# A change to a kernel

A Trainium2 kernel in raw Bass. Each change is traced through the code before it is run; then its result is given, and at the end why.

## The inputs

From the reference program:

~~~python
D_MODEL = 1024
BATCH = 1
SEQ = 1024
DEPTH = 1
CHUNK = 64
POOL_WIDTH = 1024
POOL_WINDOWS = (2, 4, 8, 16)
POOL_GROUPS = len(POOL_WINDOWS)
POOL_GROUP_WIDTH = POOL_WIDTH // POOL_GROUPS
HGRN_WIDTH = 1024
HGRN_EXPAND = 128
HGRN_HEADS = HGRN_WIDTH // HGRN_EXPAND
HGRN_HEAD_V = HGRN_WIDTH // HGRN_HEADS
MIX_WIDTH = POOL_WIDTH + HGRN_WIDTH
IN_WIDTH = 2 * POOL_WIDTH + 4 * HGRN_WIDTH
EPS = 1e-6
MIX_WIDTH_2 = D_MODEL
HEAD_DIM = 64
ATTN_WIDTH = MIX_WIDTH_2 // 2
ATTN_HEADS = ATTN_WIDTH // HEAD_DIM
SGU_WIDTH = MIX_WIDTH_2 - ATTN_WIDTH
SGU_GROUP_DIM = 64
SGU_GROUPS = SGU_WIDTH // SGU_GROUP_DIM
SGU_CHUNK = 128
DILATED_PATTERNS = ((128, 1), (512, 4), (2048, 16))
BLOCK_Q = 128
ROPE_THETA = 500000.0
ROT_DIM = HEAD_DIM // 4
ROT_HALF = ROT_DIM // 2
D_FF = ((8 * D_MODEL // 3 + 255) // 256) * 256
IN_PROJ_WIDTH = 3 * ATTN_WIDTH + 2 * SGU_WIDTH
RMS_EPS = 1e-6
LN_EPS = 1e-5
_drawn_inputs = setup_inputs
def setup_inputs(seed=0):
    out = dict(first_inputs(seed))
    for name, value in second_inputs(seed + 1).items():
        if name != "x":
            out[name + "_2"] = value
    return out
def setup_inputs(seed=0):
    import zlib
    import numpy as np
    out = dict(_drawn_inputs(seed))
    spreads = {}
    factors = {'ada_b': 3.178,
     'pool_scale': 12.975,
     'hgrn_norm_w': 10.055,
     'sgu_ln_gain_2': 6.401,
     'sgu_ln_bias_2': 35.819}
    for name, (base, spread) in spreads.items():
        noise = np.random.default_rng([zlib.crc32(name.encode()), seed]).standard_normal(out[name].shape)
        drawn = base * np.exp(spread * noise) if base else spread * noise
        out[name] = __import__('jax').numpy.asarray(drawn.astype(out[name].dtype))
    for name, factor in factors.items():
        out[name] = (out[name] * factor).astype(out[name].dtype)
    return out
~~~

## The kernel

This version passes the check below. Parts that the changes do not touch are left out, as marked.

~~~python
import math
from contextlib import ExitStack
import numpy as np
import concourse.bass as bass
import concourse.mybir as mybir
F32 = mybir.dt.float32
F32R = mybir.dt.float32r
I32 = mybir.dt.int32
ACT = mybir.ActivationFunctionType
ALU = mybir.AluOpType
AX = mybir.AxisListType
P = 128
D = 1024
S = 1024
KT = D // P
NT = S // P
HALF = 512
PAGE = 1024
HEADS = 8
SPANS = [64, 32, 16, 8, 4]
BASE = 4
NL = len(SPANS)
POOL_WINDOWS = (2, 4, 8, 16)
GROUPS = 4
# ... lines 25 to 34 left out
EPS = 1e-6
# ... lines 36 to 41 left out
NEG = -1e30
VEC = [("ada_b", 24), ("norm_pre_w", 8), ("pool_scale", 8), ("hgrn_lower_bounds", 8),
       ("hgrn_norm_w", 1), ("pre_mix_norm_2", 8), ("attn_out_norm_2", 4), ("sgu_out_norm_2", 4),
       ("pre_ffn_norm_2", 8), ("sgu_b_spatial_2", 8)]
VROW, VROWS = {}, 0
# ... lines 47 to 55 left out
RAW = 4
# ... lines 57 to 63 left out
BANK_OF = {name: b for b, name in enumerate(FIRST_PRODUCTS)}
# ... lines 65 to 88 left out
T_GROUPS = OJ // 2
# ... lines 90 to 92 left out
S0_BASE, SPAT_BASE, FREQ_BASE = 4 * T_GROUPS, 64 * T_GROUPS, 64 * T_GROUPS
# ... lines 94 to 114 left out
TASKS = 11
SPAN_TASK = [4, 5, 7, 8, 9]
SPAN_BANK = [6, 7, 6, 7, 6]
TASK_BASE, TASK_U, TASK_O, TASK_MS = 3, 6, 10, 11
C_U, C_G, C_Q, C_F, C_V, C_GH = 0, 8, 16, 24, 32, 40
IN2_BLOCKS = [0, 4, 1, 2, 3]
B_IQ, B_IK, B_IV, B_IU, B_IVS = [IN2_BLOCKS.index(_b) for _b in range(5)]
# ... lines 122 to 131 stand in the diff
def program(nc, ap):
    ctx = ExitStack()
    with ctx:
        def sb(name, shape, dt=F32):
            return ctx.enter_context(nc.sbuf_tensor(name, shape, dt))
        def sem(name):
            return ctx.enter_context(nc.semaphore(name))
        h_hi = sb("h_hi", [P, KT, S], F32R)
        h_hi_at = nc.sbuf_base - KT * S * 4
        h_lo = sb("h_lo", [P, KT, S], F32R)
        h_lo_at = nc.sbuf_base - KT * S * 4
        w_raw = sb("w_raw", [P, RAW, 1024])
        w_raw_at = nc.sbuf_base - RAW * 1024 * 4
        w_hi = sb("w_hi", [P, 2, 1024], F32R)
        w_hi_at = nc.sbuf_base - 2 * 1024 * 4
        w_lo = sb("w_lo", [P, 2, 1024], F32R)
        w_lo_at = nc.sbuf_base - 2 * 1024 * 4
        arena = sb("arena", [P, 27 * PAGE])
        arena_at = nc.sbuf_base - 27 * PAGE * 4
        ident = sb("ident", [P, P])
        ones = sb("ones", [P, P])
        cols = sb("cols", [P, VROWS])
        lvl_mask = sb("lvl_mask", [P, P + NL * 64], I32)
        st = sb("st", [P, 160])
        psum = ctx.enter_context(nc.psum_tensor("psum", [P, 8, HALF], F32))
        def rounded_pages(name, i, n):
            return nc.alloc_sbuf_tensor_at(name, [P, n * PAGE], F32R, offset=arena_at + i * PAGE * 4)
# ... lines 159 to 162 left out
        def page(i, n=1):
            return arena[:, i * PAGE:(i + n) * PAGE]
        def tiles(i, n=NT):
            return page(i, n).rearrange("p (t c) -> p t c", c=PAGE)
        def two_banks(slot):
            return psum[:, 2 * slot:2 * slot + 2, :].rearrange("p b n -> p (b n)")
        def half_bank(n, half):
            return 0 if n == 1 and half == 0 else 4
        def col(name, i=0, n=1):
            return cols[:, VROW[name] + i:VROW[name] + i + n]
        silu_c = st[:, 0:8]
        c_col = silu_c
        mod = st[:, 8:24]
        mul_a = st[:, 24:32]
        lb = st[:, 32:40]
        one_lb = st[:, 40:48]
        lb_tmp = st[:, 48:56]
        ss = st[:, 56:72]
        ms = st[:, 72:80]
        rstd = st[:, 80:88]
# ... lines 183 to 190 left out
        rstd_pair = [st[:, 152 + 4 * i:156 + 4 * i] for i in range(2)]
# ... lines 192 to 201 stand in the diff
        B_SIG, B_K, B_B, B_Q, B_QE, B_VT, B_V, B_KDT, B_KD, B_ATT = range(16, 26)
        B_SQ = 7
        B_S, B_D, B_K4, B_Q4 = 2, (3, 4, 5), 6, 1
        U_PAGES = [(16, 21), (17, 18)]
# ... lines 206 to 211 stand in the diff
        XR = tiles(0)
        XO = tiles(8)
# ... lines 214 to 217 left out
        spare_lo = nc.alloc_sbuf_tensor_at("spare_lo", [P, KT * S], F32, offset=h_lo_at).rearrange("p (k c) -> p k c", c=S)
# ... lines 219 to 228 left out
        for name, at in (("B22", w_hi_at), ("B21", w_lo_at)):
# ... lines 230 to 290 left out
        x_mid = [nc.dram_tensor(f"x_mid{i}", [NT, P, D], F32, kind="Internal").ap() for i in range(2)]
# ... lines 292 to 294 left out
        raw_in = [sem(f"raw_in{i}") for i in range(RAW)]
        w_rounded, w_ready, w_used = sem("w_rounded"), sem("w_ready"), sem("w_used")
# ... lines 297 to 310 stand in the diff
                                                    sem("lf_done"), sem("b_done"))
        eb_done, end_done, dk_done, ek_done, kdec_done, qe_done = (
            sem("eb_done"), sem("end_done"), sem("dk_done"), sem("ek_done"), sem("kdec_done"), sem("qe_done"))
        d_done, e_done, lvl_done, task_full = sem("d_done"), sem("e_done"), sem("lvl_done"), sem("task_full")
        d4_ref, d4_done, e4_done, kq4_done, base_done, att_zero = (
            sem("d4_ref"), sem("d4_done"), sem("e4_done"), sem("kq4_done"), sem("base_done"), sem("att_zero"))
# ... lines 317 to 319 left out
        pu_done, pgs_done, pg_done, win_step, pd_done, pm_full, pmix_done, pw_in, rc_in = (
            sem("pu_done"), sem("pgs_done"), sem("pg_done"), sem("win_step"), sem("pd_done"), sem("pm_full"),
            sem("pmix_done"), sem("pw_in"), sem("rc_in"))
# ... lines 323 to 325 left out
        in2_free, in2_full, lnrow_in, spat_in, bias_in, freq_in = (
# ... lines 327 to 339 left out
        silu_a_done, silu_b_done, act_a_done, act_b_done = (sem("silu_a_done"), sem("silu_b_done"), sem("act_a_done"),
# ... lines 341 to 357 stand in the diff
            q, turn = O_LANDED[name]
            s_, base = ob_in[q + (j // 4 if name != "B21" else 0)]
            return s_, base + (32 * turn if name != "B21" else 64)
# ... lines 361 to 363 left out
        w_in_fm, gate_fm, up_fm = fm(ap["w_in"]), fm(ap["w_gate_2"]), fm(ap["w_up_2"])
# ... lines 365 to 367 left out
        down_b = ap["w_down_2"][0].rearrange("(j e p) (n c) -> e n p j c", e=2, p=P, c=HALF)
# ... lines 369 to 380 stand in the diff
                src = src[0] if len(src.shape) > 2 else src
                if name == "sgu_b_spatial_2":
# ... lines 383 to 407 stand in the diff
                    load(s, slot_fm(s), w_in_fm[h + (C_F, C_GH, C_V, C_Q)[s]])
# ... lines 409 to 412 left out
            def store_t(h):
                sp.wait_ge(tw_done, 4 * h + 4)
# ... lines 415 to 422 stand in the diff
                load_head(h)
                store_t(h - 2)
                load_t(h - 1)
            load_head(T_GROUPS + 1, range(1))
            store_t(T_GROUPS - 1)
# ... lines 428 to 437 stand in the diff
                sp.dma_start(ob[name][:, j:j + 2, :], src[:, j:j + 2, :]).then_inc(ob_in[q][0], 16)
            sp.wait_ge(w_used, U_OUT)
# ... lines 440 to 566 left out
        def _(pool):
            unit_scale = ones[:].rearrange("p (a n) -> p a n", a=1).to_broadcast([P, KT, P])
            def split(u, s, landed, after, by_act=0):
                c = s % 2
                raw = w_raw[:, s, :]
                pool.wait_ge(raw_in[s], landed)
                if after is not None:
# ... lines 574 to 585 stand in the diff
                else:
# ... lines 587 to 737 left out
        def _(pe):
# ... lines 739 to 746 left out
            def fm_half(c, out, half):
                for k in range(KT):
                    mm = fm_k(c, out[:, half * HALF:(half + 1) * HALF], k, half)
                return mm
# ... lines 751 to 775 left out
            def transpose_half(n, half, ks, src=None):
                for k in ks:
                    i = T_BASE[n] + KT * (1 - half) + k
                    if i - T_BASE[n] >= 4:
                        taken(i - 3)
                    for a in range(4):
                        t = 4 * half + a
                        mm = pe.transpose(psum[:, half_bank(n, half) + k % 4, a * P:(a + 1) * P], (Y if src is None else src)[:, t, k * P:(k + 1) * P], ident[:])
                    mm.then_inc(tr_full, 1)
            def fm_half_staged(n, half, c, out, src=None):
                first = T_BASE[n] + KT * (1 - half)
                o = out[:, half * HALF:(half + 1) * HALF]
                for k in range(KT):
                    if k < 4:
                        transpose_half(n, half, [k + 4], src)
                    taken(first + k + 1)
                    mm = fm_k(c, o, k, half)
# ... lines 793 to 810 stand in the diff
                fm_unit(j % 2, out).then_inc(w_used, 1)
            def blocks128(x, i):
                return x[:, i * P:(i + 1) * P]
            def task_t0(h):
                pe.wait_ge(vt_done, h + 1)
                if not (type(h) is int and h == 0):
# ... lines 817 to 867 left out
            def head(h, z):
# ... lines 869 to 886 left out
                z(3, 0)
# ... lines 888 to 914 stand in the diff
                if half:
                    mm.then_inc(w_used, 1)
            head(0, lambda j, half: z_half(1, j, half))
            with pe.Fori(2, HEADS) as it:
# ... lines 919 to 927 left out
            def pool_mix(g):
                pe.wait_ge(pd_done, 2 * g + 2)
                pe.wait_ge(pw_in, 32)
                gr = G_ORDER[g]
                pw = page(PW[gr // 2])[:, (gr % 2) * HALF:(gr % 2 + 1) * HALF].rearrange("p (c d) -> p c d", c=2)
                for dt in range(2):
                    if g:
# ... lines 935 to 940 stand in the diff
                                           page(U_PAGES[g % 2][c])[:, half * HALF:(half + 1) * HALF],
                                           start=(c == 0), stop=(c == 1))
                    mm.then_inc(pm_full, 1)
            def pool_half(j, half):
                if half == 0:
                    pool_slot(0, j)
                    pe.wait_ge(w_ready, U_POOL + j + 1)
                mm = fm_half(j % 2, two_banks(j % 2), half)
                if half:
                    mm.then_inc(w_used, 1)
            head(HEADS - 1, pool_half)
            for g in range(1, GROUPS):
                for j in range(4):
# ... lines 954 to 959 stand in the diff
# ... lines 960 to 962 left out
                pe.matmul(o, ah[:, at], bh, start=(j == 0), stop=False)
                pe.matmul(o, ah[:, at], bl, start=False, stop=False)
                return pe.matmul(o, al[:, at], bh, start=False, stop=(j == OJ - 1))
# ... lines 966 to 1232 left out
        def _(act):
# ... lines 1234 to 1240 stand in the diff
            def root(m):
                act.wait_ge(ms_done, m + 1)
                A(ms, ms, ACT.Sqrt).then_inc(sqrt_done, 1)
            def take_hi(n, mul=None, order=range(KT)):
                for a, k in enumerate(order):
                    act.wait_ge(tr_full, T_BASE[n] + a + 1)
                    src = two_banks(T_SLOTS[n][a % len(T_SLOTS[n])])
                    if mul is None:
                        copy(h_hi[:, k, :], src).then_inc(hi_done, 1)
                    else:
                        A(h_hi[:, k, :], src, ACT.Identity, scale=mul(k)).then_inc(hi_done, 1)
            def take_hi_half(n, half, mul):
                for k in range(KT):
# ... lines 1254 to 1281 stand in the diff
                A(page(B_D[j % 3]), page(B_D[j % 3]), ACT.Exp).then_inc(e_done, 1)
            def base_exp(h):
                act.wait_ge(d4_done, h + 1)
                A(page(B_K4), page(B_Q4), ACT.Exp, scale=-1.0).then_inc(e4_done, 1)
                A(page(B_Q4), page(B_Q4), ACT.Exp).then_inc(e4_done, 1)
            def front(it, z0):
                act.wait_ge(w_used, z0 + 1)
# ... lines 1289 to 1291 left out
            def gate_sig(it):
                act.wait_ge(w_used, 4 * it + 2)
# ... lines 1294 to 1297 left out
            def decays(it):
                act.wait_ge(b_done, it + 1)
# ... lines 1300 to 1313 stand in the diff
                span_exp(h, 1)
                if not (type(h) is int and h == 0):
                    o_squares(h - 1)
                act.wait_ge(b_done, h + 1)
                A(qe, bB, ACT.Exp).then_inc(eb_done, 1)
            def take_vk(h):
                act.wait_ge(task_full, TASKS * h + 1)
# ... lines 1321 to 1326 left out
            def o_norm(h):
                act.wait_ge(task_full, TASKS * h + TASK_MS)
                A(page(B_SQ), two_banks(2), ACT.Ln, scale=1.0 / P, bias=EPS).then_inc(ln_done, 1)
                act.wait_ge(ln_done, h + 1)
                A(page(B_SQ), page(B_SQ), ACT.Exp, scale=-0.5).then_inc(rs_done, 1)
            def mix_slot(it):
# ... lines 1333 to 1341 stand in the diff
                begin(h)
                front(it, 4 * it)
                if not (type(it) is int and it == 1):
# ... lines 1345 to 1712 left out
        def _(dve):
            TT, TS, STT = dve.tensor_tensor, dve.tensor_scalar, dve.scalar_tensor_tensor
# ... lines 1715 to 1720 left out
            def stats(m, src, width, eps):
                mean_square(src, width, eps)
                invert(m)
            def take_lo(n, mul=None, order=range(KT)):
                for a, k in enumerate(order):
# ... lines 1726 to 1730 left out
                    else:
                        STT(h_lo[:, k, :], src, mul(k), hi, ALU.mult, ALU.subtract).then_inc(lo_done, 1)
            def take_lo_half(n, half, mul):
                for k in range(KT):
                    dve.wait_ge(hi_done, T_BASE[n] + KT * (1 - half) + k + 1)
                    at = h_hi[:, k, half * HALF:(half + 1) * HALF].bitcast(F32)
                    STT(h_lo[:, k, half * HALF:(half + 1) * HALF], psum[:, half_bank(n, half) + k % 4, :], mul(k), at,
# ... lines 1738 to 1748 stand in the diff
                dve.wait_ge(lb_step, 3)
# ... lines 1750 to 1795 stand in the diff
                dve.wait_ge(gsig_done, it + 1)
                m = arena[:, bass.ds((MIX + 8 + it) * PAGE, PAGE)]
                TT(m, m, two_banks(1), ALU.mult).then_inc(g_done, 1)
            def gate_f(it):
                dve.wait_ge(sig_done, it + 1)
                dve.wait_ge(lb_step, 5)
# ... lines 1802 to 1905 left out
            def back_3(h):
                dve.wait_ge(rs_done, h + 1)
                t1 = page(B_SQ)
                STT(t1, two_banks(3), col("hgrn_norm_w"), t1, ALU.mult, ALU.mult).then_inc(o1_done, 1)
                dve.wait_ge(o1_done, h + 1)
                dve.wait_ge(g_done, h + 1)
                m = arena[:, bass.ds((MIX + 8 + h) * PAGE, PAGE)]
# ... lines 1913 to 1922 stand in the diff
            def step(it):
                def next_f():
                    gate_f(it)
                    decay_sums(it)
                spans(it - 1, lambda: gate_g(it), next_f)
                decayed_keys(it)
            for it in range(1, HEADS):
# ... lines 1930 to 1939 left out
            def window(g, c):
# ... lines 1941 to 1943 left out
                for a in range(G_ORDER[g] + 1):
                    dst = page((S_A, S_B)[a % 2])
# ... lines 1946 to 1953 left out
                STT(u[:, w:S], src[:, w:S], 1.0 / w, u[:, w:S], ALU.mult, ALU.subtract).then_inc(pd_done, 1)
                dve.wait_ge(pd_done, 2 * g + c + 1)
            def pool_out(g):
                for dt in range(2):
                    dve.wait_ge(pm_full, 2 * g + dt + 1)
# ... lines 1959 to 1964 stand in the diff
            window(0, 0)
# ... lines 1966 to 1968 left out
            for g in range(1, GROUPS):
                for c in range(2):
# ... lines 1971 to 1976 stand in the diff
                    name = ("B11", "B21")[k // 4]
                    dve.wait_ge(hi_done, T_BASE[4] + k + 1)
                    STT(x_lo[name][:, k % 4, :], psum[:, 4 + k % 4, :], mul(k), x_hi[name][:, k % 4, :].bitcast(F32),
                        ALU.mult, ALU.subtract).then_inc(lo_done, 1)
# ... lines 1981 to 2533 left out
    bias = np.where(n > 0, np.log(np.maximum(n, 1)), NEG).astype(np.float32)
# ... lines 2535 to 2562 left out
~~~

## The check

Each version is built for the chip and then run in the instruction-level simulator with its race detector on. The run must end, and the outputs must be finite and agree with the reference within bounds. A version can fail by a data race, a semaphore race, a deadlock, NaN or inf, wrong values, a read of memory that it has not written, or a refusal by the build. The simulator fills memory that was never written with NaN and refuses most reads of bytes that still belong to an earlier tile.

## Change 1, to the kernel above

~~~diff
--- before.py
+++ after.py
@@ -122,10 +122,15 @@
 N_SGU, N_SGU_SQ, N_SGU_NORM = 8, 17, 28
 T_ORDER = [4, 5, 6, 7, 0, 1, 2, 3]
 PAIRS = [T_ORDER[2 * _r:2 * _r + 2] for _r in range(NT // 2)]
-M_NORM, M_LN, M_SGU, M_ATT = 0, 7, 8, 9
-M_RES = [1, 10, 16]
+M_NORM, M_LN, M_SGU, M_ATT = (0, 1), 8, 9, 10
+M_RES = [2, 11, 17]
 T_BASE = [0, 2 * KT, 4 * KT, 5 * KT, 6 * KT]
 T_END = 8 * KT
+X_BANKS = 7
+CHUNK_BUFS = 5
+GATE_PARTS = 2 * KT + 2
+def x_turn(half, k):
+    return KT * (1 - half) + k
 T_SLOTS = {2: [2, 3, 1]}
 Q_ORDER = [4, 5, 6, 7, 0, 1, 2, 3]
 Q_SLOT = {4: 2, 5: 0, 6: 1, 7: 2, 0: 3, 1: 2, 2: 3, 3: 2}
@@ -192,10 +197,12 @@
         den_ = page(26)[:, 0:AH * NT]
         X0 = 0
         ADA = 8
-        ACC = 17
-        GATE_W = [9, 10, 11, 12, 13, 14, 15, 24]
-        JUNK0, JUNK1 = 20, 21
-        ADAB = 22
+        ACC = 26
+        GATE_W = 25
+        VECS, SQUARES = 20, 21
+        WHOLE = [20, 21]
+        FIRST_HI, FIRST_LO = 22, 24
+        FIRST_RAW = 18
         GATE_ROW = 26
         NPOST = 25
         MIX = 0
@@ -206,6 +213,13 @@
         S_A, S_B = 22, 24
         PW = [23, 19]
         RC = 20
+        chunk_w = lambda c: page(ADA + 2 * (c % CHUNK_BUFS), 2).rearrange("p (k c) -> p k c", c=2 * P)
+        chunk_acc = lambda c: page(ACC)[:, 2 * P * (c % 4):2 * P * (c % 4 + 1)]
+        first_hi, first_lo = rounded_pages("first_hi", FIRST_HI, 2), rounded_pages("first_lo", FIRST_LO, 2)
+        first_hi, first_lo = [x.rearrange("p (u c) -> p u c", c=PAGE) for x in (first_hi, first_lo)]
+        first_raw = page(FIRST_RAW, 2).rearrange("p (u c) -> p u c", c=PAGE)
+        gate_part = [page(GATE_W)[:, h * HALF:(h + 1) * HALF] for h in range(2)]
+        acc_mm = psum[:, X_BANKS, P:P + 2 * KT]
         gate_row = page(GATE_ROW)
         mixp = [page(MIX + i) for i in range(16)]
         Y = tiles(16)
@@ -297,14 +311,13 @@
         c_in, const_in, vec_in, pos_in, row_in = sem("c_in"), sem("const_in"), sem("vec_in"), sem("pos_in"), sem("row_in")
         x_in = [sem(f"x_in{t}") for t in range(NT)]
         ada_in = [sem(f"ada_in{i}") for i in range(4)]
-        gate_in, gate_acc = sem("gate_in"), sem("gate_acc")
-        ones_set, vec_t, cols_done = sem("ones_set"), sem("vec_t"), sem("cols_done")
-        silu_done, ada_acc, mod_mm, mod_done = sem("silu_done"), sem("ada_acc"), sem("mod_mm"), sem("mod_done")
-        lb_step, lb_exp = sem("lb_step"), sem("lb_exp")
+        gate_in, gate_acc = [sem(f"gate_in{h}") for h in range(2)], sem("gate_acc")
+        ones_set, silu_done, ada_acc, mod_mm, mod_done = (sem("ones_set"), sem("silu_done"), sem("ada_acc"),
+                                                          sem("mod_mm"), sem("mod_done"))
+        lb_step = sem("lb_step")
         ss_done, ms_done, sqrt_done, rstd_done = sem("ss_done"), sem("ms_done"), sem("sqrt_done"), sem("rstd_done")
-        xn_done, tr_full, hi_done, lo_tmp, lo_done = (sem("xn_done"), sem("tr_full"), sem("hi_done"),
-                                                      sem("lo_tmp"), sem("lo_done"))
-        whole_done = sem("whole_done")
+        xn_done, tr_full, hi_done, lo_done = sem("xn_done"), sem("tr_full"), sem("hi_done"), sem("lo_done")
+        xt_dve, xt_act, first_ready = sem("xt_dve"), sem("xt_act"), sem("first_ready")
         sig_done, gsig_done, g_done, vt_done, q_done = (sem("sig_done"), sem("gsig_done"), sem("g_done"),
                                                         sem("vt_done"), sem("q_done"))
         f_done, k_done, fc_done, lf_done, b_done = (sem("f_done"), sem("k_done"), sem("fc_done"),
@@ -341,17 +354,21 @@
                                                             sem("act_b_done"))
         odd_sent, even_sent, as_done = sem("odd_sent"), sem("even_sent"), sem("as_done")
         a_in, a_ready = [sem(f"a_in{j}") for j in range(4)], sem("a_ready")
-        b_in = [(s_, 32) for s_ in ada_in] + [(bias_in, 16), (freq_in, FREQ_BASE + 16)]
+        b_in = [(s_, 64) for s_ in ada_in] + [(bias_in, 16), (freq_in, FREQ_BASE + 16)]
         b22_taken, t_sum, t_rounded = sem("b22_taken"), sem("t_sum"), sem("t_rounded")
         x_ready = {"T1": sem("t1_ready"), "T2": sem("t2_ready"), "T3": sem("t3_ready"), "T4": sem("t4_ready"),
                    "B22": sem("b22_ready")}
         ln2_done = sem("ln2_done")
         o_step, o_hi, oa_lo, ob_lo, o_ssum, o_tsum, o_sums, o_p1 = (yb_full, sp_hi, sp_lo, v_done, kd_done, pg_done, pd_done, gsig_done)
         tw_in, tw_done, tw_sent = spat_in, s0_done, freq_in
-        ob_in = [(c_in, 16), (const_in, 32), (vec_in, 16 * len(VEC)), (gate_in, 16 * KT), (rc_in, 16), (pw_in, 32), (pos_in, 16)]
+        ob_in = [(c_in, 16), (const_in, 32), (vec_in, 16 * len(VEC)), (gate_in[0], 16 * (KT + 1)), (rc_in, 16), (pw_in, 32), (pos_in, 16)]
         qb_in = {"B11": (c_in, 112), "B12": (const_in, 128), "B22": (rc_in, 48), "B21": (vec_in, 16 * len(VEC) + 64)}
         def landed_q(name):
             return qb_in[name][0], qb_in[name][1] + 16
+        def xt_taken(i):
+            k = i % KT
+            by_dve = (k % 2 == 0) == (i < KT)
+            return (xt_dve if by_dve else xt_act), 4 * (i // KT) + k // 2 + 1
         def raw_ready(k):
             return (lo_done if k % 2 else hi_done), T_BASE[3] + (2 if k in (4, 5) else 4 if k in (6, 7) else 6 if k < 2 else 8)
         def landed_b(name, j):
@@ -369,12 +386,25 @@
         @block.sync
         def _(sp):
             ada_v = ap["ada_w"][0].rearrange("(k p) n -> k p n", p=P)
-            def load_ada(k):
-                sp.dma_start(page(ADA + 2 * (k % 4), 2), ada_v[k][:, 0:2 * D]).then_inc(ada_in[k % 4], 16)
+            ada_c = ap["ada_w"][0].rearrange("(k p) (a f c) -> a f p k c", p=P, a=3, c=P)
+            def load_chunk(c):
+                for a in range(2):
+                    sp.dma_start(chunk_w(c)[:, :, a * P:(a + 1) * P], ada_c[a][c]).then_inc(ada_in[c % 4], 16)
+            def load_x0(t):
+                sp.dma_start(tiles(X0)[:, t, :], ap["x"][0, t * P:(t + 1) * P, :]).then_inc(x_in[t], 16)
+            def slot_fm(s):
+                return w_raw[:, s, :].rearrange("p (k c) -> p k c", c=P)
+            def slot_tm(s):
+                return w_raw[:, s, :].rearrange("p (k c) -> p k c", c=HALF)
+            def load(s, dst, src):
+                sp.dma_start(dst, src).then_inc(raw_in[s], 16)
             sp.dma_start(c_col, ap["c"].rearrange("a (k p) -> p (a k)", p=P), allow_slow_non_contiguous=True).then_inc(c_in, 16)
-            for k in range(4):
-                load_ada(k)
+            load_x0(4)
+            load_x0(6)
+            load_chunk(0)
             sp.dma_start(ident[:], ap["k_ident"]).then_inc(const_in, 16)
+            load_x0(0)
+            load_x0(2)
             for name, n in VEC:
                 r = VROW[name]
                 src = ap[name]
@@ -383,25 +413,18 @@
                     flat = src
                 else:
                     flat = src.rearrange("a (r c) -> (a r) c", c=P)
-                sp.dma_start(arena[r:r + n, JUNK0 * PAGE:JUNK0 * PAGE + P], flat).then_inc(vec_in, 16)
+                sp.dma_start(arena[r:r + n, VECS * PAGE:VECS * PAGE + P], flat).then_inc(vec_in, 16)
+            for s, c in enumerate((C_F, C_GH, C_V, C_Q)):
+                load(s, first_raw[:, s, :].rearrange("p (k c) -> p k c", c=P) if s < 2 else slot_fm(s), w_in_fm[c])
+            for c in range(1, KT):
+                if c >= CHUNK_BUFS:
+                    sp.wait_ge(ada_acc, KT * (c - CHUNK_BUFS + 1))
+                load_chunk(c)
+            for s in range(2):
+                sp.wait_ge(first_ready, 1)
+                load(s, slot_fm(s), w_in_fm[1 + (C_F, C_GH)[s]])
             sp.dma_start(lvl_mask[:], ap["k_level_mask"]).then_inc(const_in, 16)
-            for k in range(4, KT):
-                sp.wait_ge(ada_acc, k - 3)
-                load_ada(k)
-            def slot_fm(s):
-                return w_raw[:, s, :].rearrange("p (k c) -> p k c", c=P)
-            def slot_tm(s):
-                return w_raw[:, s, :].rearrange("p (k c) -> p k c", c=HALF)
-            def load(s, dst, src):
-                sp.dma_start(dst, src).then_inc(raw_in[s], 16)
-            for s, c in enumerate((C_F, C_GH, C_V, C_Q)):
-                load(s, slot_fm(s), w_in_fm[c])
             sp.dma_start(pos.bitcast(I32), ap["positions_2"][0].rearrange("(t p) -> p t", p=P), allow_slow_non_contiguous=True).then_inc(pos_in, 16)
-            sp.dma_start(arena[0:1, ADAB * PAGE:(ADAB + 1) * PAGE], ap["ada_b"][0:1, 2 * D:3 * D]).then_inc(row_in, 16)
-            sp.dma_start(page(NPOST), ap["norm_post_w"][0].partition_broadcast(P)).then_inc(row_in, 16)
-            sp.wait_ge(ada_acc, KT)
-            for k in range(KT):
-                sp.dma_start(page(GATE_W[k]), ada_v[k][:, 2 * D:3 * D]).then_inc(gate_in, 16)
             def load_head(h, slots=range(4)):
                 for s in slots:
                     sp.wait_ge(w_ready, 4 * h + s - 3)
@@ -415,8 +438,8 @@
                 for name in T_NAMES:
                     sp.dma_start(out_t[name][:, bass.ds(2 * h, 2), :], t_page[name]).then_inc(tw_sent, 16)
                 sp.wait_ge(tw_sent, 64 * h + 64)
-            load_head(1)
-            sp.wait_ge(gate_acc, KT)
+            load_head(1, range(2, 4))
+            sp.wait_ge(ada_acc, KT * KT)
             sp.wait_ge(tr_full, 2 * KT)
             load_t(0)
             with sp.Fori(2, T_GROUPS + 1) as h:
@@ -428,10 +451,25 @@
             load_head(T_GROUPS + 1, range(1, 4))
             with sp.Fori(T_GROUPS + 2, HEADS) as h:
                 load_head(h)
+            def load_gate(m):
+                k, h = m // 2, m % 2
+                if m >= 2:
+                    sp.wait_ge(gate_acc, m - 1)
+                if k < KT:
+                    sp.dma_start(gate_part[h], ada_v[k][:, 2 * D + h * HALF:2 * D + (h + 1) * HALF]).then_inc(gate_in[h], 16)
+                elif k == KT:
+                    sp.dma_start(gate_part[h][0:1, :], ap["ada_b"][0:1, 2 * D + h * HALF:2 * D + (h + 1) * HALF]).then_inc(gate_in[h], 16)
+                else:
+                    sp.dma_start(gate_part[h], ap["norm_post_w"][0, h * HALF:(h + 1) * HALF].partition_broadcast(P)).then_inc(row_in, 16)
+            gate_loads = {(2, 2): range(0, 2), (2, 3): range(2, 7), (3, 1): range(7, 12), (3, 2): range(12, 16), (3, 3): range(16, 20)}
             for i, g in enumerate(G_ORDER):
                 for s in range(4):
                     sp.wait_ge(w_ready, U_POOL + 4 * i + s - 3)
                     load(s, slot_fm(s), w_in_fm[2 * g + s // 2 + (C_U, C_G)[s % 2]])
+                    if (i, s) == (2, 2):
+                        sp.wait_ge(task_full, TASKS * (HEADS - 1) + TASK_O)
+                    for m in gate_loads.get((i, s), ()):
+                        load_gate(m)
             def load_out(name, j):
                 q = O_LANDED[name][0] + (j // 4 if name != "B21" else 0)
                 src = out_t[name] if name[0] == "T" else out_w[int(name[1] == "1")][int(name[2] == "2")]
@@ -574,12 +612,20 @@
                     pool.wait_ge(*after)
                 pool.tensor_tensor(w_hi[:, c, :].rearrange("p (a n) -> p a n", n=P), raw.rearrange("p (a n) -> p a n", n=P),
                                    unit_scale, ALU.mult).then_inc(w_rounded, 1)
-                pool.wait_ge(w_rounded, u + (1 - by_act))
+                pool.wait_ge(w_rounded, u + (2 * KT - 3 - by_act))
                 pool.tensor_tensor(w_lo[:, c, :], raw, w_hi[:, c, :].bitcast(F32), ALU.subtract).then_inc(w_ready, 1)
+            TT = pool.tensor_tensor
+            for s in range(4):
+                pool.wait_ge(raw_in[s], 16)
+            for k in range(KT):
+                at = slice(k * P, (k + 1) * P)
+                pool.wait_ge(w_rounded, 2 * k + 1)
+                x = TT(w_lo[:, :, at], first_raw[:, :, at], w_hi[:, :, at].bitcast(F32), ALU.subtract)
+                x.then_inc(first_ready, 1) if k < KT - 1 else x.then_inc(w_ready, 2)
+                pool.wait_ge(w_rounded, 2 * k + 2)
+                x = TT(first_lo[:, :, at], w_raw[:, 2:4, at], first_hi[:, :, at].bitcast(F32), ALU.subtract)
+                x.then_inc(first_ready, 1) if k < KT - 1 else x.then_inc(w_ready, 2)
             pool.wait_ge(ones_set, 1)
-            for s in range(4):
-                split(s, s, 16, None if s < 2 else (w_used, s - 1))
-            TT = pool.tensor_tensor
             def t_sum_ahead(i, name):
                 if name == "T3":
                     pool.wait_ge(tw_in, 64 * i)
@@ -793,18 +839,40 @@
                 return mm
             def ready(u):
                 pe.wait_ge(w_ready, u + 1)
+            x0 = tiles(X0)
+            def x_transposes(half):
+                for k in range(KT):
+                    i = x_turn(half, k)
+                    if i >= X_BANKS:
+                        pe.wait_ge(*xt_taken(i - X_BANKS))
+                    for a in range(4):
+                        t = 4 * half + a
+                        mm = pe.transpose(psum[:, i % X_BANKS, a * P:(a + 1) * P], x0[:, t, k * P:(k + 1) * P], ident[:])
+                    mm.then_inc(tr_full, 1)
+            def chunk_sums(c):
+                pe.wait_ge(ada_acc, KT * (c + 1))
+                for a in range(2):
+                    mm = pe.matmul(acc_mm[:, 2 * c + a:2 * c + a + 1], chunk_acc(c)[:, a * P:(a + 1) * P], ones[:, 0:1], start=True, stop=True)
+                mm.then_inc(mod_mm, 1)
+            def first_weights(u):
+                return [x[:, u % 2, :] for x in ((w_hi, w_lo) if u < 2 else (first_hi, first_lo))]
+            def first_k(u, half, k):
+                wh, wl = [x[:, k * P:(k + 1) * P] for x in first_weights(u)]
+                xh, xl = [x[:, k, half * HALF:(half + 1) * HALF] for x in (h_hi, h_lo)]
+                o = psum[:, 2 * u + half, :]
+                pe.matmul(o, wh, xh, start=(k == 0), stop=False)
+                pe.matmul(o, wh, xl, start=False, stop=False)
+                return pe.matmul(o, wl, xh, start=False, stop=(k == KT - 1))
+            pe.wait_ge(const_in, 16)
+            pe.wait_ge(xn_done, 4)
+            x_transposes(1)
             pe.wait_ge(vec_in, 16 * len(VEC))
-            pe.wait_ge(const_in, 32)
-            pe.transpose(psum[:, 1, 0:VROWS], arena[0:VROWS, JUNK0 * PAGE:JUNK0 * PAGE + P], ident[0:VROWS, 0:VROWS]).then_inc(vec_t, 1)
-            x0 = tiles(X0)
+            pe.transpose(psum[:, X_BANKS, 0:VROWS], arena[0:VROWS, VECS * PAGE:VECS * PAGE + P], ident[0:VROWS, 0:VROWS]).then_inc(mod_mm, 1)
+            pe.wait_ge(ones_set, 1)
+            chunk_sums(0)
             pe.wait_ge(xn_done, NT)
-            transpose_half(0, 1, range(4), x0)
-            pe.wait_ge(ada_acc, KT)
-            pe.wait_ge(ones_set, 1)
-            acc = page(ACC, 2)
-            for f in range(16):
-                mm = pe.matmul(psum[:, 0, f:f + 1], acc[:, f * P:(f + 1) * P], ones[:, 0:1], start=True, stop=True)
-            mm.then_inc(mod_mm, 1)
+            x_transposes(0)
+            chunk_sums(1)
             V, KD, ATTN, SST = page(B_V), page(B_KD), page(B_ATT), page(B_S)
             def z_unit(u, j, out):
                 pe.wait_ge(w_ready, u + 1)
@@ -888,27 +956,37 @@
                 task_span(h, 3)
                 z(3, 1)
                 task_span(h, 4)
-            pe.wait_ge(mod_done, 1)
-            ready(0)
-            fm_half_staged(0, 1, 0, two_banks(0), x0)
-            transpose_half(0, 0, range(4), x0)
-            ready(1)
-            fm_half(1, two_banks(1), 1)
-            fm_half_staged(0, 0, 0, two_banks(0), x0).then_inc(w_used, 1)
-            fm_half(1, two_banks(1), 0).then_inc(w_used, 1)
-            pe.wait_ge(sig_done, 1)
-            z_unit(2, 2, two_banks(0))
-            pe.wait_ge(gate_acc, KT)
-            pe.wait_ge(row_in, 32)
-            for n in range(2):
-                pe.matmul(psum[:, 6 + n, :], ones[:], page(GATE_W[0])[:, n * HALF:(n + 1) * HALF], start=True, stop=False)
-                mm = pe.matmul(psum[:, 6 + n, :], ones[0:1, :], arena[0:1, ADAB * PAGE + n * HALF:ADAB * PAGE + (n + 1) * HALF],
-                               start=False, stop=True)
-            mm.then_inc(mod_mm, 1)
-            pe.wait_ge(g_done, 1)
-            z_unit(3, 3, two_banks(1))
+            for i in range(2 * KT - X_BANKS, 2 * KT):
+                pe.wait_ge(*xt_taken(i))
+            for k in range(KT):
+                if k + 2 < KT:
+                    chunk_sums(k + 2)
+                if k < KT - 1:
+                    pe.wait_ge(first_ready, 2 * k + 2)
+                else:
+                    ready(3)
+                pe.wait_ge(hi_done, 2 * k + 2)
+                pe.wait_ge(lo_done, 2 * k + 2)
+                for u in range(3):
+                    for half in range(2):
+                        mm = first_k(u, half, k)
+                    if k == KT - 1:
+                        mm.then_inc(w_used, 1)
+                first_k(3, 0, k)
+            pe.wait_ge(mod_done, 2 * KT + 1)
+            for k in range(KT):
+                mm = first_k(3, 1, k)
+            mm.then_inc(w_used, 1)
+            def gate_rows():
+                pe.wait_ge(gate_acc, GATE_PARTS)
+                pe.wait_ge(pmix_done, 4)
+                for n in range(2):
+                    mm = pe.matmul(psum[:, 6 + n, :], ones[:], page(ACC)[:, n * HALF:(n + 1) * HALF], start=True, stop=True)
+                mm.then_inc(mod_mm, 1)
             def z_half(it, j, half):
                 if half == 0:
+                    if type(it) is int and j == 1:
+                        pe.wait_ge(g_done, 1)
                     pe.wait_ge((vt_done, q_done, sig_done, g_done)[j], it + j // 2)
                     pe.wait_ge(w_ready, 4 * it + (j + 1))
                 mm = fm_half(j % 2, two_banks(j % 2), half)
@@ -935,6 +1013,8 @@
                         pe.wait_ge(pmix_done, 2 * g + dt - 1)
                     else:
                         pe.wait_ge(o1_done if dt == 0 else ln_done, HEADS)
+                    if g == GROUPS - 2 and dt == 1:
+                        pe.wait_ge(mod_done, 2 * KT + 2)
                     for half in range(2):
                         for c in range(2):
                             mm = pe.matmul(psum[:, 4 + 2 * dt + half, :], pw[:, c, dt * P:(dt + 1) * P],
@@ -954,6 +1034,8 @@
                     pool_unit(g, j)
                     if g == 1 and j < 2:
                         (task_o, task_ms)[j](HEADS - 1)
+                    if g == GROUPS - 1 and j == 2:
+                        gate_rows()
                 pool_mix(g - 1)
             def out_tile(n, j, t):
                 at = slice(t * P, (t + 1) * P)
@@ -1234,7 +1316,7 @@
             A = act.activation
             def copy(out, in_):
                 return A(out, in_, ACT.Copy)
-            for t in range(NT):
+            for t in (5, 7, 1, 3):
                 act.dma_start(tiles(X0)[:, t, :], ap["x"][0, t * P:(t + 1) * P, :]).then_inc(x_in[t], 16)
             act.wait_ge(c_in, 16)
             A(silu_c, c_col, ACT.Silu).then_inc(silu_done, 1)
@@ -1254,28 +1336,54 @@
                     act.wait_ge(tr_full, T_BASE[n] + KT * (1 - half) + k + 1)
                     A(h_hi[:, k, half * HALF:(half + 1) * HALF], psum[:, half_bank(n, half) + k % 4, :], ACT.Identity,
                       scale=mul(k)).then_inc(hi_done, 1)
-            for t in range(NT):
+            def x_square(i, t):
                 act.wait_ge(x_in[t], 16)
-                if t:
-                    act.wait_ge(ss_done, t)
-                A(page(JUNK1), tiles(X0)[:, t, :], ACT.Square, accum_out=ss[:, t:t + 1]).then_inc(ss_done, 1)
-            root(M_NORM)
-            act.wait_ge(rstd_done, 1)
-            for t in T_ORDER:
+                if i:
+                    act.wait_ge(ss_done, i)
+                A(page(SQUARES), tiles(X0)[:, t, :], ACT.Square, accum_out=ss[:, t:t + 1]).then_inc(ss_done, 1)
+            def x_root(half):
+                act.wait_ge(ms_done, M_NORM[1 - half] + 1)
+                q = ms[:, 4 * half:4 * half + 4]
+                A(q, q, ACT.Sqrt).then_inc(sqrt_done, 1)
+            def xt_copy(half, k):
+                i = x_turn(half, k)
+                act.wait_ge(tr_full, i + 1)
+                copy(spare_lo[:, k, half * HALF:(half + 1) * HALF], psum[:, i % X_BANKS, :]).then_inc(xt_act, 1)
+            def first_round(k):
+                at = slice(k * P, (k + 1) * P)
+                copy(w_hi[:, :, at], first_raw[:, :, at]).then_inc(w_rounded, 1)
+                copy(first_hi[:, :, at], w_raw[:, 2:4, at]).then_inc(w_rounded, 1)
+            for i, t in enumerate((4, 5, 6, 7)):
+                x_square(i, t)
+            x_root(1)
+            for i, t in enumerate((0, 1, 2, 3)):
+                x_square(4 + i, t)
+            x_root(0)
+            for k in (1, 3):
+                xt_copy(1, k)
+            act.wait_ge(rstd_done, 2)
+            for t in (2, 3):
                 A(tiles(X0)[:, t, :], tiles(X0)[:, t, :], ACT.Identity, scale=rstd[:, t:t + 1]).then_inc(xn_done, 1)
+            for k in (5, 7):
+                xt_copy(1, k)
+            for k in (0, 2, 4, 6):
+                xt_copy(0, k)
+            for s in range(4):
+                act.wait_ge(raw_in[s], 16)
+            first_round(0)
+            first_round(1)
+            for k in range(KT):
+                act.wait_ge(mod_done, 2 * k + 3)
+                for half in (1, 0):
+                    act.wait_ge(*xt_taken(x_turn(half, k)))
+                A(h_hi[:, k, :], spare_lo[:, k, :], ACT.Identity, scale=mul_a[:, k:k + 1], bias=mod[:, k:k + 1]).then_inc(hi_done, 1)
+                if k >= 2:
+                    act.wait_ge(lo_done, 2 * k - 2)
+                A(page(WHOLE[k % 2]), spare_lo[:, k, :], ACT.Identity, scale=mul_a[:, k:k + 1], bias=mod[:, k:k + 1]).then_inc(hi_done, 1)
+                if k + 2 < KT:
+                    first_round(k + 2)
             act.wait_ge(lb_step, 1)
-            A(lb_tmp, lb_tmp, ACT.Exp).then_inc(lb_exp, 1)
-            act.wait_ge(mod_done, 2)
-            for half in (1, 0):
-                for k in range(KT):
-                    i = KT * (1 - half) + k
-                    act.wait_ge(tr_full, i + 1)
-                    src = psum[:, half_bank(0, half) + k % 4, :]
-                    A(h_hi[:, k, half * HALF:(half + 1) * HALF], src, ACT.Identity, scale=mul_a[:, k:k + 1], bias=mod[:, k:k + 1]).then_inc(hi_done, 1)
-                    if k % 2:
-                        if i >= 2:
-                            act.wait_ge(lo_done, i - 1)
-                        A(page(JUNK0)[:, HALF:D], src, ACT.Identity, scale=mul_a[:, k:k + 1], bias=mod[:, k:k + 1]).then_inc(whole_done, 1)
+            A(lb_tmp, lb_tmp, ACT.Exp).then_inc(silu_done, 1)
             bB, qe, vt = page(B_B), page(B_QE), page(B_VT)
             def span_exp(h, j):
                 act.wait_ge(d_done, NL * h + j + 1)
@@ -1300,14 +1408,14 @@
                 A(end_decay, bB.rearrange("p (c t) -> p c t", t=P)[:, :, P - 1], ACT.Exp).then_inc(end_done, 1)
                 act.wait_ge(dk_done, it + 1)
                 A(page(B_KDT), page(B_KDT), ACT.Exp).then_inc(ek_done, 1)
-            def take_q(it, z0):
+            def take_q(it, z0, slot=1):
                 act.wait_ge(w_used, z0 + 4)
                 if not (type(it) is int and it == 0):
                     act.wait_ge(lvl_done, NL * it)
-                copy(page(B_Q), two_banks(1)).then_inc(q_done, 1)
-            def take_v(it, z0):
+                copy(page(B_Q), two_banks(slot)).then_inc(q_done, 1)
+            def take_v(it, z0, slot=0):
                 act.wait_ge(w_used, z0 + 3)
-                copy(vt, two_banks(0)).then_inc(vt_done, 1)
+                copy(vt, two_banks(slot)).then_inc(vt_done, 1)
             def begin(h):
                 base_exp(h)
                 span_exp(h, 0)
@@ -1333,9 +1441,9 @@
                 return arena[:, bass.ds((MIX + 8 + it) * PAGE, PAGE)]
             front(0, 0)
             gate_sig(0)
-            take_v(0, 0)
+            take_v(0, 0, 2)
             log_f(0)
-            take_q(0, 0)
+            take_q(0, 0, 3)
             decays(0)
             def step(it):
                 h = it - 1
@@ -1738,11 +1846,12 @@
                         ALU.mult, ALU.subtract).then_inc(lo_done, 1)
             dve.memset(ones[:], 1.0).then_inc(ones_set, 1)
             def small_vectors():
-                dve.wait_ge(vec_t, 1)
-                dve.tensor_copy(cols[:], psum[:, 1, 0:VROWS]).then_inc(cols_done, 1)
-                dve.wait_ge(cols_done, 1)
+                dve.wait_ge(mod_mm, 1)
+                dve.tensor_copy(cols[:], psum[:, X_BANKS, 0:VROWS]).then_inc(mod_done, 1)
+                dve.wait_ge(mod_done, 1)
+            def lower_bounds():
                 TT(lb_tmp, col("hgrn_lower_bounds", 0, 8), col("hgrn_lower_bounds", 0, 8), ALU.subtract).then_inc(lb_step, 1)
-                dve.wait_ge(lb_exp, 1)
+                dve.wait_ge(silu_done, 2)
                 dve.reciprocal(lb, lb_tmp).then_inc(lb_step, 1)
                 dve.wait_ge(lb_step, 2)
                 TT(lb_tmp, lb_tmp, lb, ALU.mult).then_inc(lb_step, 1)
@@ -1750,46 +1859,61 @@
                 TT(lb, lb_tmp, lb_tmp, ALU.subtract).then_inc(lb_step, 1)
                 dve.wait_ge(lb_step, 4)
                 TS(one_lb, lb, -1.0, 1.0, ALU.mult, ALU.add).then_inc(lb_step, 1)
+            def x_stats(half):
+                dve.wait_ge(ss_done, 4 * (2 - half))
+                TS(ms[:, 4 * half:4 * half + 4], ss[:, 4 * half:4 * half + 4], 1.0 / D, EPS, ALU.mult, ALU.add).then_inc(ms_done, 1)
+            def x_rstd(half):
+                dve.wait_ge(sqrt_done, M_NORM[1 - half] + 1)
+                dve.reciprocal(rstd[:, 4 * half:4 * half + 4], ms[:, 4 * half:4 * half + 4]).then_inc(rstd_done, 1)
+                dve.wait_ge(rstd_done, M_NORM[1 - half] + 1)
+            def x_scale(t):
+                TS(tiles(X0)[:, t, :], tiles(X0)[:, t, :], rstd[:, t:t + 1], None, ALU.mult).then_inc(xn_done, 1)
+            def xt_copy(half, k):
+                i = x_turn(half, k)
+                dve.wait_ge(tr_full, i + 1)
+                dve.tensor_copy(spare_lo[:, k, half * HALF:(half + 1) * HALF], psum[:, i % X_BANKS, :]).then_inc(xt_dve, 1)
+            def chunk_sum(c):
+                dve.wait_ge(ada_in[c % 4], 32 * (c // 4 + 1))
+                w, acc = chunk_w(c), chunk_acc(c)
+                TS(acc, w[:, 0, :], silu_c[:, 0:1], None, ALU.mult).then_inc(ada_acc, 1)
+                for k in range(1, KT):
+                    dve.wait_ge(ada_acc, KT * c + k)
+                    STT(acc, w[:, k, :], silu_c[:, k:k + 1], acc, ALU.mult, ALU.add).then_inc(ada_acc, 1)
+            def chunk_shift(c):
+                dve.wait_ge(mod_mm, c + 2)
+                by_chunk = lambda x: x.rearrange("p (a k) -> p k a", a=2)[:, c, :]
+                TT(by_chunk(mod), acc_mm[:, 2 * c:2 * c + 2], by_chunk(col("ada_b", 0, 16)), ALU.add).then_inc(mod_done, 1)
+                dve.wait_ge(mod_done, 2 * c + 2)
+                STT(mul_a[:, c:c + 1], mod[:, 8 + c:9 + c], 1.0, col("norm_pre_w", c), ALU.add, ALU.mult).then_inc(mod_done, 1)
+            def low_part(k):
+                dve.wait_ge(hi_done, 2 * k + 2)
+                TT(h_lo[:, k, :], page(WHOLE[k % 2]), h_hi[:, k, :].bitcast(F32), ALU.subtract).then_inc(lo_done, 2)
+            x_stats(1)
+            x_rstd(1)
+            for t in (4, 5, 6, 7):
+                x_scale(t)
             dve.wait_ge(silu_done, 1)
-            acc = page(ACC, 2)
-            x0 = tiles(X0)
+            chunk_sum(0)
+            x_stats(0)
+            for k in (0, 2):
+                xt_copy(1, k)
+            x_rstd(0)
+            for t in (0, 1):
+                x_scale(t)
+            for k in (4, 6):
+                xt_copy(1, k)
+            small_vectors()
+            chunk_shift(0)
+            chunk_sum(1)
+            for k in (1, 3, 5, 7):
+                xt_copy(0, k)
             for k in range(KT):
-                if k == 4:
-                    dve.wait_ge(ss_done, NT)
-                    stats(M_NORM, ss[:, 0:8], D, EPS)
-                dve.wait_ge(ada_in[k % 4], 16 * (k // 4 + 1))
-                w = page(ADA + 2 * (k % 4), 2)
-                if k == 0:
-                    TS(acc, w, silu_c[:, 0:1], None, ALU.mult).then_inc(ada_acc, 1)
-                else:
-                    dve.wait_ge(ada_acc, k)
-                    STT(acc, w, silu_c[:, k:k + 1], acc, ALU.mult, ALU.add).then_inc(ada_acc, 1)
-            small_vectors()
-            dve.wait_ge(mod_mm, 1)
-            TT(mod, psum[:, 0, 0:16], col("ada_b", 0, 16), ALU.add).then_inc(mod_done, 1)
-            dve.wait_ge(mod_done, 1)
-            STT(mul_a, mod[:, 8:16], 1.0, col("norm_pre_w", 0, 8), ALU.add, ALU.mult).then_inc(mod_done, 1)
-            dve.wait_ge(mod_done, 2)
-            for half in (1, 0):
-                for k in range(KT):
-                    i = KT * (1 - half) + k
-                    dve.wait_ge(hi_done, i + 1)
-                    if k % 2:
-                        dve.wait_ge(whole_done, i // 2 + 1)
-                        x = page(JUNK0)[:, HALF:D]
-                    else:
-                        if i:
-                            dve.wait_ge(lo_done, i - 1)
-                        x = page(JUNK0)[:, 0:HALF]
-                        TS(x, psum[:, half_bank(0, half) + k % 4, :], mul_a[:, k:k + 1], mod[:, k:k + 1], ALU.mult, ALU.add).then_inc(lo_tmp, 1)
-                        dve.wait_ge(lo_tmp, i // 2 + 1)
-                    TT(h_lo[:, k, half * HALF:(half + 1) * HALF], x, h_hi[:, k, half * HALF:(half + 1) * HALF].bitcast(F32), ALU.subtract).then_inc(lo_done, 1)
-            gate_sum = page(GATE_W[0])
-            dve.wait_ge(gate_in, 16 * KT)
-            TS(gate_sum, gate_sum, silu_c[:, 0:1], None, ALU.mult).then_inc(gate_acc, 1)
-            for k in range(1, KT):
-                dve.wait_ge(gate_acc, k)
-                STT(gate_sum, page(GATE_W[k]), silu_c[:, k:k + 1], gate_sum, ALU.mult, ALU.add).then_inc(gate_acc, 1)
+                if k + 2 < KT:
+                    chunk_sum(k + 2)
+                if k + 1 < KT:
+                    chunk_shift(k + 1)
+                low_part(k)
+            lower_bounds()
             sig, kk_, bb, qq, qe = page(B_SIG), page(B_K), page(B_B), page(B_Q), page(B_QE)
             b_chunks = bb.rearrange("p (c t) -> p c t", t=P)
             def gate_g(it):
@@ -1913,10 +2037,6 @@
                 TT(m, m, t1, ALU.mult).then_inc(o_done, 1)
             gate_f(0)
             gate_g(0)
-            dve.wait_ge(mod_mm, 2)
-            dve.wait_ge(row_in, 32)
-            TT(gate_row, two_banks(3), page(NPOST), ALU.mult).then_inc(mod_done, 1)
-            dve.wait_ge(mod_done, 3)
             dve.memset(page(B_ATT), 0.0).then_inc(att_zero, 1)
             decay_sums(0)
             decayed_keys(0)
@@ -1959,6 +2079,23 @@
                     dve.wait_ge(pg_done, 2 * g + dt + 1)
                     m = mixp[2 * G_ORDER[g] + dt]
                     STT(m, two_banks(2 + dt), col("pool_scale", 2 * G_ORDER[g] + dt), m, ALU.mult, ALU.mult).then_inc(pmix_done, 1)
+            def gate_sum(m):
+                k, h = m // 2, m % 2
+                acc = page(ACC)[:, h * HALF:(h + 1) * HALF]
+                dve.wait_ge(gate_in[h], 16 * (k + 1))
+                if k:
+                    dve.wait_ge(gate_acc, m - 1)
+                if k == 0:
+                    TS(acc, gate_part[h], silu_c[:, 0:1], None, ALU.mult).then_inc(gate_acc, 1)
+                elif k < KT:
+                    STT(acc, gate_part[h], silu_c[:, k:k + 1], acc, ALU.mult, ALU.add).then_inc(gate_acc, 1)
+                else:
+                    TT(acc[0:1, :], acc[0:1, :], gate_part[h][0:1, :], ALU.add).then_inc(gate_acc, 1)
+            def gate_rows():
+                dve.wait_ge(mod_mm, KT + 2)
+                dve.wait_ge(row_in, 32)
+                TT(gate_row, two_banks(3), page(NPOST), ALU.mult).then_inc(mod_done, 1)
+            gate_sums = {(1, 1): range(0, 5), (2, 0): range(5, 10), (2, 1): range(10, 14), (3, 0): range(14, 18)}
             h = HEADS - 1
             spans(h, lambda: pool_gate(0, 0), lambda: pool_gate(0, 1))
             dve.wait_ge(task_full, TASKS * h + TASK_O)
@@ -1971,6 +2108,10 @@
                     window(g, c)
                     if g > 1 or c:
                         pool_gate(g, c)
+                    for m in gate_sums.get((g, c), ()):
+                        gate_sum(m)
+                if g == GROUPS - 1:
+                    gate_rows()
                 pool_out(g - 1)
             def take_b11(mul, ks):
                 for k in ks:
~~~

### Trace

1. The diff in order.
- Constants: `M_NORM` pair, `X_BANKS = 7`, `CHUNK_BUFS = 5`, `GATE_PARTS = 18`.
- Pages: ACC and GATE_ROW 26, GATE_W 25, VECS/SQUARES/WHOLE 20-21, first_raw 18-19, first_hi 22-23, first_lo 24-25; `acc_mm` in bank 7.
- Semaphores: `gate_in` pair, `xt_dve`, `xt_act`, `first_ready`; `b_in` 64, `ob_in` 144.
- SP: `load_chunk` on `ada_in[c % 4]`, x loads split with ACT, weights into first_raw and w_raw, `load_gate` in the pool loop.
- Pool: first four splits by k slices, with a new `w_rounded` offset.
- PE: x transposes in banks 0-6, `chunk_sums`, `first_k`, `gate_rows`, new waits in `z_half` and `pool_mix`.
- ACT: squares, `xt_copy`, `first_round`, modulated writes, `take_v`/`take_q` slots 2 and 3.
- DVE: per-chunk sums, `low_part`, `lower_bounds`, `gate_sum`, `gate_rows`.

2. Totals first. `ada_in[i]` receives chunks i and i+4, two DMAs each: 4*16 = 64, as in `b_in`. `gate_in[0]` receives m = 0,2..16: nine loads, 144 = 16*(KT+1). `hi_done` and `lo_done` each reach 16 = `T_BASE[1]`. `mod_done` is 1 + 16 = 17, then 18. `mod_mm` is 1 + 8 = 9, then 10 = KT+2. `w_rounded` is 16 after the first four units, and split(4) makes 17 = 4 + 13. The totals agree.

3. x transposes. Turns i = 0..15 use bank i%7, and from i = 7 PE waits on `xt_taken(i-7)`. Turn 0 is DVE count 1, turn 1 is ACT count 1, turn 8 (k=0, second pass) is ACT count 5, and turn 9 is DVE count 5. The copies are issued in that order (DVE 0,2,4,6 then 1,3,5,7; ACT the opposite). Before writing banks 0-6 again, PE waits for turns 9..15. `spare_lo` shares h_lo's bytes; `low_part(k)` waits for `hi_done` 2k+2, after both ACT reads of column k. This closes.

4. Chunk buffers. `load_chunk(c)` fills pages 8+2*(c%5). Chunk 0 uses 8-9 and chunk 4 uses 16-17. Chunk 5 reuses 8-9 after `sp.wait_ge(ada_acc, 8)`, when chunk 0 is summed. The bytes are not reused early.

5. Do the semaphores follow the buffers? There are five buffers but four semaphores: `.then_inc(ada_in[c % 4], 16)`. DVE's first consumer waits `dve.wait_ge(ada_in[0], 32)`. Chunk 0 contributes 16+16 to `ada_in[0]`, and chunk 4 contributes 16+16 to the same one. What keeps chunk 4 behind DVE's wait? SP issues chunk 0, ident, x tiles 0 and 2, the vectors and four weight loads, then `for c in range(1, KT)` with a wait only `if c >= CHUNK_BUFS`. For c = 1,2,3,4 there is no wait. No SP wait at all precedes chunk 4 in the printed SP sequence.

6. Test by values. Four DMAs can be in flight on `ada_in[0]`: chunk 0 a=0, chunk 0 a=1, chunk 4 a=0 and chunk 4 a=1. The Trainium skill's DMA page says each DMA's 16 comes from engines that finish independently, that completion is not FIFO per issuing engine, and that with two DMAs in flight on one semaphore a threshold can be met by the later one's increments. So 32 can consist of chunk 0's a=0 plus parts of the others, with chunk 0 not fully landed. `TS(acc, w[:, 0, :], silu_c[:, 0:1], ...)` would then read bytes still being written. Transfers issued between them do not order them.

7. The same for c = 5. SP waits for `ada_acc` 8 (chunk 0 summed), then issues chunk 5 on `ada_in[1]`. DVE's wait for chunk 1 is `ada_in[1] >= 32`, in `chunk_sum(1)`, which comes after `chunk_sum(0)`, x_stats and several copies. Nothing orders chunk 5 after that wait. Chunks 6 and 7 have the same gap against chunks 2 and 3. The removed code had `sp.wait_ge(ada_acc, k - 3)` from k = 4, so each semaphore was reused only after its earlier wait had passed. The finding stands.

8. Other shared semaphores. `const_in`: PE waits for 16 while lvl_mask adds the next 16. SP issues lvl_mask after `first_ready` 1, which needs ACT's `first_round`, which follows ACT's waits on `tr_full`, which follow PE's wait. That is ordered. `raw_in[0]` and `raw_in[1]` are reloaded after `first_ready` 1, behind Pool's and ACT's waits for 16. Ordered. The removed PE wait `const_in` 32 may have protected lvl_mask; its readers are left out.

9. Gate loads. m=2 waits for `gate_acc` 1, m=18 for 17, m=19 for 18; each part is free and, up to m=17, its semaphore already waited on. SP at (2,3) needs sum 4, run by DVE at (1,1), whose loads 0..4 are issued by then. At (3,1) m=11 needs 10 sums, reached at DVE (2,0). At (3,2) m=15 needs 14, from (2,1). At (3,3) m=17 needs 16, from (3,0). PE `gate_rows` after j=2 needs 18 sums and `pmix_done` 4, reached without unit j=3. No cycle appears. Banks 6-7 are guarded for pool_mix(2), dt=1 by `mod_done` 18.

10. Page 25. `first_weights(3)` reads first_lo[:, 1], which is page 25, and B_ATT is also 25 (the last of range(16, 26)). DVE runs `gate_f(0)`, `gate_g(0)`, then `dve.memset(page(B_ATT), 0.0)`. Printed waits are `lb_step` 5, and `sig_done` and `gsig_done`, which rest on `w_used` 1 and 2. PE reads page 25 in `first_k(3, 1, k)` after `w_used` 3, up to `w_used` 4. The removed `mod_mm` 2 wait stood before this memset. No printed line orders the memset after unit 3, so this is a likely data race; part of gate_f is left out.

11. Slots after the first head. V is taken from banks 4-5 and Q from 6-7. `z_half(1,0)` waits for `vt_done` 1, behind ACT's sigmoid of slot 0; `z_half(1,1)` waits for `q_done` 1 and `g_done` 1, so slot 1 is free. This closes.

12. Ranking. The chunk semaphore fault is met first, at DVE's first `chunk_sum`, and exists on every schedule because no wait separates chunk 0's and chunk 4's increments. The page 25 overlap comes much later and partly rests on unseen lines. The forecast is that the race detector reports a semaphore race on `ada_in`; a data race report is the nearest alternative.

Verdict before the run: it fails with a semaphore race (chance of passing: 5 in 100).

### Result

The version failed with a semaphore race.

~~~text
SemaphoreRace: DVE (I-10384) waits for semaphore $120 ada_in0 >= 32, which can be met by SP (I-76) (incremented it to 16), SP (I-77) (incremented it to 32) and also by SP (I-101) (incremented it to 48), SP (I-102) (incremented it to 64): on hardware the wait may pass after either.
~~~

## Trying a fix

Steps 5 to 7: SP I-76 and I-77 are chunk 0's loads, I-101 and I-102 chunk 4's, all on `ada_in0`. Each buffer needs its own semaphore. Step 10's page 25 memset likewise needs `w_used` 4, and step 8's `lvl_mask` likely needs `const_in` 32.

~~~diff
--- before.py
+++ after.py
@@ -311,5 +311,5 @@
         c_in, const_in, vec_in, pos_in, row_in = sem("c_in"), sem("const_in"), sem("vec_in"), sem("pos_in"), sem("row_in")
         x_in = [sem(f"x_in{t}") for t in range(NT)]
-        ada_in = [sem(f"ada_in{i}") for i in range(4)]
+        ada_in = [sem(f"ada_in{i}") for i in range(CHUNK_BUFS)]
         gate_in, gate_acc = [sem(f"gate_in{h}") for h in range(2)], sem("gate_acc")
         ones_set, silu_done, ada_acc, mod_mm, mod_done = (sem("ones_set"), sem("silu_done"), sem("ada_acc"),
@@ -355,5 +355,5 @@
         odd_sent, even_sent, as_done = sem("odd_sent"), sem("even_sent"), sem("as_done")
         a_in, a_ready = [sem(f"a_in{j}") for j in range(4)], sem("a_ready")
-        b_in = [(s_, 64) for s_ in ada_in] + [(bias_in, 16), (freq_in, FREQ_BASE + 16)]
+        b_in = [(s_, 64) for s_ in ada_in[:3]] + [(ada_in[3], 32), (bias_in, 16), (freq_in, FREQ_BASE + 16)]
         b22_taken, t_sum, t_rounded = sem("b22_taken"), sem("t_sum"), sem("t_rounded")
         x_ready = {"T1": sem("t1_ready"), "T2": sem("t2_ready"), "T3": sem("t3_ready"), "T4": sem("t4_ready"),
@@ -390,5 +390,5 @@
             def load_chunk(c):
                 for a in range(2):
-                    sp.dma_start(chunk_w(c)[:, :, a * P:(a + 1) * P], ada_c[a][c]).then_inc(ada_in[c % 4], 16)
+                    sp.dma_start(chunk_w(c)[:, :, a * P:(a + 1) * P], ada_c[a][c]).then_inc(ada_in[c % CHUNK_BUFS], 16)
             def load_x0(t):
                 sp.dma_start(tiles(X0)[:, t, :], ap["x"][0, t * P:(t + 1) * P, :]).then_inc(x_in[t], 16)
@@ -1874,5 +1874,5 @@
                 dve.tensor_copy(spare_lo[:, k, half * HALF:(half + 1) * HALF], psum[:, i % X_BANKS, :]).then_inc(xt_dve, 1)
             def chunk_sum(c):
-                dve.wait_ge(ada_in[c % 4], 32 * (c // 4 + 1))
+                dve.wait_ge(ada_in[c % CHUNK_BUFS], 32 * (c // CHUNK_BUFS + 1))
                 w, acc = chunk_w(c), chunk_acc(c)
                 TS(acc, w[:, 0, :], silu_c[:, 0:1], None, ALU.mult).then_inc(ada_acc, 1)
@@ -2038,4 +2038,6 @@
             gate_f(0)
             gate_g(0)
+            dve.wait_ge(w_used, 4)
+            dve.wait_ge(const_in, 32)
             dve.memset(page(B_ATT), 0.0).then_inc(att_zero, 1)
             decay_sums(0)
~~~

Chunks 5, 6 and 7 now reuse the semaphores of chunks 0, 1 and 2 only after the matching sums. Totals are 64, 64, 64, 32 and 32, so `b_in` starts its fourth entry at 32. The two DVE waits need nothing that DVE does later. The remaining risks are a left-out user of `ada_in` and a further race that the first report hid; both weigh less than the closed fault. Chance of passing: 73 in 100.

The patched version failed with a data race.

~~~text
PsumBankConflict: PSUM bank conflict (core 0): DVE READ(psum) and the earlier PE WRITE(psum) both use PSUM bank 7, partitions 0-31, and nothing orders them: the earlier instruction is PE instruction #35 and engine DVE is only synchronized with PE instructions through #33. Two engines may not access one 2048-byte PSUM bank within the same 32-partition quadrant at the same time, reads included and whether or not their bytes overlap (here partitions 0-127 on PE and 0-127 on DVE): the bank is one single-ported RAM per partition and the hardware does not arbitrate. On trn2 the NEFF runs to completion and NRT reports TRAINIUM_NC_ERROR_TYPE_PSUM_COLLISION (NRT_EXEC_COMPLETED_WITH_ERR, code 1004), a colliding read can return corrupted data and a colliding Activation or DVE write is mostly dropped; measured for every pairing of a PE write, an Activation read or write and a DVE read or write in one block, clean across quadrants and across banks. Order the two with a semaphore wait, or put them on different banks. (neuron-cc's scheduler fences such pairs, in a pass concourse does not run; Tile 
~~~

### A second try, on top of the first

The `ada_in0` race is gone, and a fault it hid shows; the message is cut after "Tile". DVE reads bank 7 while PE instruction #35 may write it, and is synchronized only through #33. By count, `x_transposes(1)` and the vector transpose come first, then the two matmuls of `chunk_sums(0)`, likely #34 and #35. `small_vectors` copies bank 7 after `mod_mm` 1, while `chunk_sums(0)` waits only for `ones_set` and `ada_acc`. Change 1 put `acc_mm` in that bank; disjoint columns do not help. Likewise `chunk_sums(c)` can meet the `acc_mm` read of `chunk_shift(c - 1)`. PE must wait for each read: `mod_done` 1 is the copy, and 2c is that shift's add. One wait in `chunk_sums` covers all eight chunks; unit 3 already waits for 17.

~~~diff
--- before.py
+++ after.py
@@ -852,4 +852,5 @@
             def chunk_sums(c):
                 pe.wait_ge(ada_acc, KT * (c + 1))
+                pe.wait_ge(mod_done, max(1, 2 * c))
                 for a in range(2):
                     mm = pe.matmul(acc_mm[:, 2 * c + a:2 * c + a + 1], chunk_acc(c)[:, a * P:(a + 1) * P], ones[:, 0:1], start=True, stop=True)
~~~

Every write to `acc_mm` now follows the last DVE read of bank 7. A cycle is the new risk: in round k PE waits for `mod_done` 2k + 4, which `chunk_shift(k + 1)` gives before `low_part(k)` and which needs only `chunk_sums(k + 1)` from the round before. No count changes. Bank use after the first head, where V and Q moved to slots 2 and 3, rests partly on left-out lines and could hide a further conflict. Chance of passing: 70 in 100.

The patched version passed the check.

The messages name two races, on `ada_in0` and in bank 7, and with both ordered the version passes; the patched version was not run on a chip. The patch cures both and keeps five buffers. "Each buffer needs its own semaphore" is too strong: an SP wait before reuse would also serve. "needs only `chunk_sums(k + 1)`" is false: DVE also runs `chunk_sum(k + 2)` first. That `chunk_sums(c)` can meet the read of `chunk_shift(c - 1)` holds only from c = 2: DVE runs `chunk_shift(0)` before `chunk_sum(1)`, so the wait for `ada_acc` 16 already orders `chunk_sums(1)` after that read. The waits for `w_used` 4 and `const_in` 32 guess at left-out lines, are unproven alone, and hold `decay_sums(0)` behind unit 3.

## Why change 1 failed

The Trainium skill's DMA page gives the first rule: a wait for one load's count is unsafe when a later load on the same semaphore may be in flight together with it. Before the change, SP's wait for `ada_acc` `k - 3` put each reuse after the consumer's wait. The two DMAs of one chunk may share a semaphore, since the wait is for their whole sum.

The Trainium skill's PSUM page gives the second: two engines may not access one bank in the same quadrant at the same time, even at different bytes. Before the change the vector transpose used bank 1 and the ada sums bank 0, so the sums could not meet the copy of `cols`, and there was one batch of sums with one read after it.

A chip would be exposed too: the DMA page reports stale reads measured on trn2 from this sharing, so chunk 0 could be summed before it has fully landed. This kernel on a chip: not run.

The trace in hindsight. The forecast was right. Step 5 decided it and step 6 supplied the hardware rule. Step 7's pairs on the other semaphores follow from the same lines and were not tested alone. Step 10's page 25 race is likely but rests partly on left-out bodies; no run reported it. The patched version still has `first_lo[:, 1]` on page 25 and puts a wait for `w_used` 4 before the memset. Step 11 also leans on left-out lines of `front`. The trace missed bank 7, where PE's `chunk_sums(0)` may write while DVE's `small_vectors` reads; the second run showed it.

To carry over. When a change cycles DMA loads through more buffers than semaphores, check for each semaphore that its next load is issued only after the consumer has passed the wait for the previous one, or after the previous loads on it have completed; a free buffer for the next load proves neither. When it moves PSUM results into a shared bank, check that a wait orders every two accesses by different engines to one quadrant of the bank, a write after the other engine's last read included, whatever the columns.
